# A change to a kernel

A Trainium2 kernel in raw Bass. Each change is traced through the code before it is run; then its result is given, and at the end why.

## The inputs

From the reference program:

~~~python
D_MODEL = 1024
BATCH = 1
SEQ = 1024
DEPTH = 1
HEAD_DIM = 64
FOX_HEADS = 8
DIL_GROUPS = ((128, 1), (512, 4), (2048, 16))
DIL_HEADS_PER_GROUP = 4
DIL_HEADS = DIL_HEADS_PER_GROUP * len(DIL_GROUPS)
D_FF = 4 * D_MODEL
ROPE_THETA = 500000.0
ROPE_DIM = HEAD_DIM // 4
Q_BLOCK = 128
EPS = 1e-6
NEG_INF = -1e30
FOX_W = FOX_HEADS * HEAD_DIM
DIL_W = DIL_HEADS * HEAD_DIM
DIL_OUT_W = DIL_HEADS_PER_GROUP * HEAD_DIM
IN_SPLIT_SIZES = (FOX_W, FOX_W, FOX_W, FOX_HEADS, DIL_W, DIL_W, DIL_W, D_MODEL, D_MODEL)
D_IN = sum(IN_SPLIT_SIZES)
kernel_name = 'hybrid_fox_dilated_gated_block'
_drawn_inputs = setup_inputs
def setup_inputs(seed: int = 0) -> dict:
    key = jax.random.key(seed)
    ks = jax.random.split(key, 12)
    f32 = jnp.float32
    def nrm(k, shape, fan_in):
        return jax.random.normal(k, shape, f32) * (fan_in ** -0.5)
    return {
        'x': jax.random.normal(ks[0], (BATCH, SEQ, D_MODEL), f32),
        'norm_attn_g': 1.0 + 0.02 * jax.random.normal(ks[1], (DEPTH, D_MODEL), f32),
        'w_in': nrm(ks[2], (DEPTH, D_MODEL, D_IN), D_MODEL),
        'b_forget': 2.0 + 0.5 * jax.random.normal(ks[3], (DEPTH, FOX_HEADS), f32),
        'w_branch_a': nrm(ks[4], (DEPTH, FOX_W, D_MODEL), FOX_W),
        'w_branch_b': nrm(ks[5], (DEPTH, DIL_OUT_W, D_MODEL), DIL_OUT_W),
        'w_out': nrm(ks[6], (DEPTH, D_MODEL, D_MODEL), D_MODEL),
        'norm_mlp_g': 1.0 + 0.02 * jax.random.normal(ks[7], (DEPTH, D_MODEL), f32),
        'w_up': nrm(ks[8], (DEPTH, D_MODEL, D_FF), D_MODEL),
        'w_down': nrm(ks[9], (DEPTH, D_FF, D_MODEL), D_FF),
        'norm_final_g': 1.0 + 0.02 * jax.random.normal(ks[10], (D_MODEL,), f32),
    }
def setup_inputs(seed=0):
    import zlib
    import numpy as np
    out = dict(_drawn_inputs(seed))
    spreads = {}
    factors = {'norm_attn_g': 6.822, 'norm_mlp_g': 8.932, 'norm_final_g': 8.483}
    for name, (base, spread) in spreads.items():
        noise = np.random.default_rng([zlib.crc32(name.encode()), seed]).standard_normal(out[name].shape)
        drawn = base * np.exp(spread * noise) if base else spread * noise
        out[name] = __import__('jax').numpy.asarray(drawn.astype(out[name].dtype))
    for name, factor in factors.items():
        out[name] = (out[name] * factor).astype(out[name].dtype)
    return out
~~~

## The kernel

This version passes the check below. Parts that the changes do not touch are left out, as marked.

~~~python
from contextlib import ExitStack
import concourse.bass as bass
from concourse import mybir
ALU = mybir.AluOpType
ACT = mybir.ActivationFunctionType
BF16 = mybir.dt.bfloat16
F32 = mybir.dt.float32
F32R = mybir.dt.float32r
AX_X = mybir.AxisListType.X
P = 128
D = 1024
S = 1024
KC = D // P
HD = 64
HALF = 512
EPS = 1e-6
NEG = -1e30
FOX_HEADS = 8
FOX_W = FOX_HEADS * HD
DILATIONS = (1, 4, 16)
DIL_W = 4 * HD * len(DILATIONS)
COL_FA = 3 * FOX_W
COL_QB = COL_FA + FOX_HEADS
COL_KB = COL_QB + DIL_W
COL_VB = COL_KB + DIL_W
COL_GA = COL_VB + DIL_W
COL_GB = COL_GA + D
QSCALE = float(HD) ** -0.5
FF_BLOCKS = 8
N_DIL = 2 * len(DILATIONS)
N_FOX = FOX_HEADS // 2
N_GATE = KC
CH0 = 1
CH_OUT = CH0 + 3 * (N_DIL + N_FOX + N_GATE)
PRIME = 1
STEPS = 16
MIX = N_DIL + N_FOX
GROUP_STEPS = ((0, 1, 2), (3, 4, 5), (6, 7, 8), (9, 10, 11), (12, 13), (14, 15))
GROUP_OUT = {g[-1] + 1: n for n, g in enumerate(GROUP_STEPS[:5])}
def dil_of(t):
    return DILATIONS[t // 2] if t < N_DIL else None
def column(G):
    t, s = divmod(G, STEPS)
    if t >= N_DIL:
        return G
    return (((t // 2) * 8 + s // 2) * 2 + t % 2) * 2 + s % 2
def key_tiles(t, i):
    dil = dil_of(t)
    if dil is None:
        return [(j, "causal" if j == i else None) for j in range(i + 1)]
    if dil == 16:
        return [(i, "twoblock")]
    if i % (8 // dil) == 0:
        return [(i, "causal")]
    return [(i - 1, "prev"), (i, "causal")]
def tiles_of(G):
    return key_tiles(G // STEPS, G % STEPS // 2)
def units_of(G):
    n = len(tiles_of(G))
    return [(a, min(a + 4, n)) for a in range(0, n, 4)]
def units_before(G):
    return sum(len(units_of(x)) for x in range(G))
def tile_tokens(ap, t, i):
    d = dil_of(t)
    if d in (None, 1):
        return ap[:, i * P:(i + 1) * P]
    v = ap.rearrange("p (l r) -> p r l", r=d)
    if d == 4:
        return v[:, i // 2, (i % 2) * P:(i % 2 + 1) * P]
    return v[:, 2 * i:2 * i + 2, :]
def tile_view(ap, t):
    return ap.rearrange("p (r l) -> p r l", r=2) if dil_of(t) == 16 else ap
def natural(ap, t):
    d = dil_of(t)
    return ap if d in (None, 1) else ap.rearrange("p (l r) -> p r l", r=d)
def ordered(ap, t):
    d = dil_of(t)
    return ap if d in (None, 1) else ap.rearrange("p (r l) -> p r l", r=d)
def after(eng, sem, n):
    if n > 0:
        eng.wait_ge(sem, n)
def build(nc, x, g_attn, w_in, b_forget, w_branch, w_out, g_mlp, w_up, w_down, g_final, rope, out):
# ... lines 83 to 89 left out
    with ExitStack() as ctx:
        def sb(name, shape, dt):
            return ctx.enter_context(nc.sbuf_tensor(name, shape, dt))
        def sem(name):
            return ctx.enter_context(nc.semaphore(name))
# ... lines 95 to 97 left out
        raw = sb("raw", [P, 2, 1024], F32)
        wsp = sb("wsp", [P, 2, 2, 1024], F32R)
# ... lines 100 to 119 left out
        PS = [ctx.enter_context(nc.psum_tensor(f"ps{i}", [P, 1024], F32)) for i in range(4)]
        MASK = {"causal": masks[:, 0, :], "prev": masks[:, 1, :], "twoblock": masks[:, 2, :]}
        k_st = [[work[:, (2 * b + h) * 1024:(2 * b + h + 1) * 1024] for h in range(2)] for b in range(2)]
        v_nat = work[:, 4 * 1024:6 * 1024].rearrange("p (t h s d) -> p t h s d", t=8, h=2, s=2)
# ... lines 124 to 126 left out
        k_raw, v_raw = tmp[:, 4, :], tmp[:, 5, :]
        rope_c, rope_s = tmp[:, 0, :], tmp[:, 1, :]
        psc = [PS[0], PS[1]]
        def psp(u, g):
            return (PS[0] if u <= N_DIL and g % 2 else PS[3])[:, HALF:2 * HALF]
        pso = PS[3][:, 0:HALF]
        lrow = [tmp[0:4, 0, :], tmp[0:4, 1, :], tmp[0:4, 3, :]]
        def q_raw(t):
            return tmp[:, 2 + t % 2, :]
        def probs(G):
            if G < STEPS * N_DIL:
                return tmp[:, 6, (G % 2) * 256:(G % 2 + 1) * 256]
            return tmp[:, G % 2, :]
# ... lines 140 to 144 left out
        def raw_at(n):
            return (raw[:, 1, :], raw[:, 0, :], tmp[:, 2, :], tmp[:, 4, :])[n % 4]
        def wsp_at(n, part):
            return (wsp[:, 1, part, :], wsp[:, 0, part, :], work[:, 8192 + part * 1024:9216 + part * 1024],
                    work[:, 10240 + part * 1024:11264 + part * 1024])[n % 4]
        def loaded_at(n):
            return ((w_in_s[1], 28 + n // 4), (w_in_s[0], 29 + n // 4), (w_in_s[2], 1 + n // 4),
                    (w_in_s[3], 1 + n // 4))[n % 4]
# ... lines 153 to 159 left out
        w_lo = sem("w_lo")
# ... lines 161 to 177 left out
        raw_out = sem("raw_out")
        roped = sem("roped")
        half_done = sem("half_done")
        k_hi = sem("k_hi")
        k_lo = sem("k_lo")
# ... lines 183 to 185 left out
        v_hi = sem("v_hi")
        v_lo = sem("v_lo")
# ... lines 188 to 246 left out
        def _(sp):
            def load_chunk(slot, src, dst=None):
                dst = raw[:, slot, :] if dst is None else dst
                n = src.shape[1] * src.shape[2]
                sp.dma_start(dst[:, 0:n].rearrange("p (k c) -> p k c", k=src.shape[1]), src).then_inc(w_in_s[slot], 16)
# ... lines 252 to 272 left out
            def xcol(m):
                sp.dma_start(tmp[:, 0, :].rearrange("p (t c) -> p t c", t=8),
                             x_t[:, :, bass.ds(m * P, P) if not isinstance(m, int) else slice(m * P, m * P + P)]
                             ).then_inc(xcol_in, 16)
            SLOT = (1, 0, 2, 3)
# ... lines 278 to 282 left out
            for n in range(KC):
# ... lines 284 to 286 left out
                if n + 4 < KC:
                    sp.wait_ge(w_lo, CH_OUT + n + 1)
                    load_chunk(SLOT[n % 4], w_out_v[:, :, (n + 4) * P:(n + 5) * P], raw_at(n + 4))
            with sp.Fori(0, FF_BLOCKS) as b:
                for c in range(8):
                    sp.wait_ge(w_lo, b * 8 + (CH_OUT + KC + c - 4 + 1))
                    if c < 4:
                        src = w_up_v[:, :, bass.ds(b * 512 + c * P, P)]
                    else:
                        src = w_dn_v[:, bass.ds(b * 4, 4), (c - 4) * 256:(c - 3) * 256]
                    load_chunk(SLOT[c % 4], src, raw_at(c))
            sp.wait_ge(w_lo, CH_OUT + KC + 8 * FF_BLOCKS)
            sp.dma_start(tmp[:, 2, :], g_final).then_inc(gfin_in, 16)
            for i in range(8):
# ... lines 301 to 307 left out
            def step(ins):
                n[0] += 1
                ins.then_inc(consts, 1)
            def settle():
                pool.wait_ge(consts, n[0])
# ... lines 313 to 344 left out
        N_CONST = 8 + 5 + 1 + 3 + 2
        @block.tensor
        def _(pe):
            def split_products(ps, w, mv, ks, last_inc=None):
                ins = None
                for half in range(2):
                    cols = slice(half * HALF, (half + 1) * HALF)
                    for k in range(ks):
                        for n, (wp, mp) in enumerate(((0, 0), (0, 1), (1, 0))):
                            ins = pe.matmul(ps[:, cols], w(wp, k), mv(mp, k)[:, cols],
                                            start=(k == 0 and n == 0), stop=(k == ks - 1 and n == 2))
                return ins
            def w_of(c):
                return lambda part, k: wsp[:, c % 2, part, k * P:(k + 1) * P]
            def h_at(part, k):
                return hspl[:, part, k, :]
# ... lines 361 to 372 left out
            pe.wait_ge(xlo, 16)
            pe.wait_ge(w_lo, 1)
            split_products(PS[0], w_of(0), h_at, KC).then_inc(w_used, 1)
            def project(u, g, a, b):
                c = CH0 + 3 * u + g // 2
                cols = slice((g % 2) * HALF, (g % 2 + 1) * HALF)
                if a == 0:
                    after(pe, raw_out, 6 * u + g - (1 if u <= N_DIL and g else 0))
                    pe.wait_ge(w_lo, c + 1)
                for n in range(a, b):
                    k, (wp, mp) = n // 3, ((0, 0), (0, 1), (1, 0))[n % 3]
                    ins = pe.matmul(psp(u, g), wsp[:, c % 2, wp, k * P:(k + 1) * P], hspl[:, mp, k, cols],
                                    start=(n == 0), stop=(n == 23), skip_group_check=True)
                if b == 24:
                    ins.then_inc(w_used if g % 2 else half_done, 1)
            def project_part(G, part):
                t, s = divmod(G, STEPS)
                if t + 1 < MIX:
                    g = next(n for n, steps in enumerate(GROUP_STEPS) if s in steps)
                    per = 24 // len(GROUP_STEPS[g])
                    a = (s - GROUP_STEPS[g][0]) * per
                    project(t + 1, g, a + per * part // 3, a + per * (part + 1) // 3)
            def scores(G):
                t, s = divmod(G, STEPS)
                h = s % 2
                tiles = tiles_of(G)
                if s == 0:
                    pe.wait_ge(k_lo, 2 * t + 2)
                pe.wait_ge(q_lo, 2 * G + 2)
                after(pe, exp_done, G - 1)
                ps = psc[G % 2]
                base = tiles[0][0]
                end = tiles[-1][0] + 1 - base
                for c0 in range(0, end, 4):
                    n = min(4, end - c0)
                    o = ps[:, c0 * P:(c0 + n) * P]
                    kc = slice((base + c0) * P, (base + c0 + n) * P)
                    ops = [(q_st[:, G % 3, 0, :], k_st[t % 2][h][:, kc], o),
                           (q_st[:, G % 3, 1, :], k_st[t % 2][h][:, kc], o)]
                    if t >= N_DIL:
                        ops.append((fsel[:, 2 * (t - N_DIL) + h, :], fbias[:, kc], o))
                    for j, mask in tiles:
                        if mask and c0 <= j - base < c0 + n:
# ... lines 416 to 420 left out
            def transposes(G):
                pe.wait_ge(exp_done, G + 1)
                if G % STEPS == 1:
                    pe.wait_ge(v_lo, 2 * (G // STEPS) + 2)
                for n, (a, b) in enumerate(units_of(G)):
                    u = units_before(G) + n
                    after(pe, pt_lo, u - 1)
                    for k in range(a, b):
                        ins = pe.transpose(PS[2][:, (u % 2) * HALF + (k - a) * P:(u % 2) * HALF + (k - a + 1) * P],
                                           probs(G)[:, k * P:(k + 1) * P], ident[:])
                    ins.then_inc(tr_done, 1)
            def out_transpose(i):
                pe.wait_ge(on_done, 2 * i + 2)
                pe.transpose(pso[:, 256:256 + P], o_nat[:, i % 2, :], ident[:]).then_inc(ot_done, 1)
            def values(G):
                t, s = divmod(G, STEPS)
                tiles = tiles_of(G)
                pe.wait_ge(pt_lo, units_before(G + 1))
                pe.wait_ge(v_lo, 2 * t + 2)
                after(pe, on_done, G)
                after(pe, ote_done, (G - 1) // 2)
# ... lines 442 to 448 left out
            def value_transposes(t):
                pe.wait_ge(raw_out, 6 * t + 6)
                pe.wait_ge(pt_lo, units_before(STEPS * t + 1))
                for i in range(8):
                    ins = pe.transpose(PS[2][:, i * P:(i + 1) * P], v_raw[:, i * P:(i + 1) * P], ident[:])
                    if i % 4 == 3:
                        ins.then_inc(vt_done, 1)
            def mixer_steps(first, last):
                for G in range(first, last + 4):
                    if G < last:
                        scores(G)
                    if G < last:
                        project_part(G, 0)
                    if first <= G - 1 < last:
                        transposes(G - 1)
                    if G < last:
                        project_part(G, 1)
                    if G < last:
                        project_part(G, 2)
                    if G % 2 == 0 and G - 4 >= first:
                        out_transpose((G - 4) // 2)
                    if first <= G - 2 < last:
                        values(G - 2)
                    if G % STEPS == 1 and G < last:
                        value_transposes(G // STEPS)
# ... lines 474 to 480 left out
            pe.wait_ge(ote_done, 8 * N_DIL)
            pe.wait_ge(raw_out, 6 * (N_DIL + 1))
            lse_v = rowsum[:, 0:96].rearrange("p (g i c) -> p g i c", g=3, i=8)
            for g in range(3):
# ... lines 485 to 500 left out
            mixer_steps(STEPS * N_DIL, STEPS * MIX)
            pe.wait_ge(exp_done, STEPS * MIX)
            pe.wait_ge(pt_lo, units_before(STEPS * MIX))
            pe.wait_ge(ote_done, 8 * MIX)
            with pe.Fori(0, N_GATE // 2) as it:
                for n in range(6):
                    m, j = divmod(n, 3)
                    c = CH0 + 3 * MIX + n
                    if j < 2:
                        pe.wait_ge(sig_ok, it * 4 + (2 * m + j) + PRIME)
                        pe.wait_ge(w_lo, it * 6 + (c + 1))
                        split_products(PS[j], w_of(c), h_at, KC).then_inc(w_used, 1)
                    else:
                        pe.wait_ge(br_lo, 6)
                        pe.wait_ge(gmul, it * 4 + 2 * m + PRIME)
                        pe.wait_ge(w_lo, it * 6 + (c + 1))
                        split_products(PS[2], w_of(c), lambda part, k: br_in[:, part, k, :], 4)
                        split_products(PS[3], lambda part, k, c=c: wsp[:, c % 2, part, (4 + k) * P:(5 + k) * P],
# ... lines 519 to 521 left out
            for n in range(KC):
# ... lines 523 to 527 left out
                ins.then_inc(xct_done, 1)
                pe.wait_ge(w_lo, CH_OUT + n + 1)
                if n >= 2:
                    pe.wait_ge(resid, n - 1)
# ... lines 532 to 535 left out
            def mean_square(done):
                for half in range(2):
                    cols = slice(half * HALF, (half + 1) * HALF)
                    ins = pe.matmul(PS[0][:, cols], mean_w[:], tmp[:, 3, cols], start=True, stop=True)
                ins.then_inc(done, 1)
# ... lines 541 to 543 left out
            with pe.Fori(0, FF_BLOCKS) as b:
                for j in range(4):
# ... lines 546 to 550 left out
                    else:
                        pe.wait_ge(u_r, b * 4 + (j - 1) + PRIME)
                    pe.wait_ge(w_lo, b * 8 + (CH_OUT + KC + j + 1))
                    split_products(PS[j % 2], lambda part, k: wsp_at(j, part)[:, k * P:(k + 1) * P], h_at,
                                   KC).then_inc(w_used, 1)
                for m in range(8):
                    if m % 2 == 0:
                        pe.wait_ge(w_lo, b * 8 + (CH_OUT + KC + 4 + m // 2 + 1))
                    if m < 2:
                        pe.wait_ge(dn_add, b * 8 + PRIME)
# ... lines 561 to 584 left out
        def _(act):
# ... lines 586 to 588 left out
            def link(ins):
                chain[0] += 1
                ins.then_inc(achain, 1)
                act.wait_ge(achain, chain[0])
            def split_hi(c, wait=0):
                act.wait_ge(w_in_s[c % 2], 16 * (c // 2 + 1))
                after(act, w_used, c - 1)
                act.copy(wsp[:, c % 2, 0, :], raw[:, c % 2, :]).then_inc(w_hi, 1)
            for half in range(2):
                for i in range(4):
# ... lines 599 to 616 left out
            act.wait_ge(consts, N_CONST)
            act.copy(spread[:], spread_f[:]).then_inc(spread_ok, 1)
            act.wait_ge(fz_ok, 1)
            fz, fe = tmp[0:FOX_HEADS, 0, :], tmp[0:FOX_HEADS, 1, :]
# ... lines 621 to 624 left out
            def group_wait(u, g):
                if g % 2:
                    act.wait_ge(w_used, CH0 + 3 * u + g // 2 + 1)
                else:
                    act.wait_ge(half_done, 3 * u + g // 2 + 1)
            def raw_evacuate(u, g):
                group_wait(u, g)
                if g == 0:
                    after(act, k_lo, 2 * u)
                elif g == 2:
                    after(act, q_lo, 2 * STEPS * (u - 1))
                    act.wait_ge(fbias_ok, 1)
                elif g == 4:
                    after(act, vt_done, 2 * u)
                    if u < N_DIL:
                        act.wait_ge(roped, 8 * u + 8)
                half = g % 2
                if g < 4:
                    dst = (k_raw if g < 2 else q_raw(u))[:, half * HALF:(half + 1) * HALF]
                    src = psp(u, g)
                else:
                    d = dil_of(u) or 1
                    n = HALF // d
                    dst = v_raw.rearrange("p (r l) -> p r l", r=d)[:, :, half * n:(half + 1) * n]
                    src = psp(u, g).rearrange("p (l r) -> p r l", r=d)
                act.copy(dst, src).then_inc(raw_out, 1)
            def k_stack(u):
                act.wait_ge(raw_out, 6 * u + 2)
                if u < N_DIL:
                    act.wait_ge(roped, 8 * u + 4)
                after(act, qk_done, STEPS * (u - 1))
                for h, row in ((0, 0), (1, 64)):
                    act.copy(ordered(k_st[u % 2][h][row:row + 64], u), natural(k_raw[row:row + 64], u)).then_inc(k_hi, 1)
            def q_tile(G):
                t, s = divmod(G, STEPS)
                act.wait_ge(raw_out, 6 * t + 4)
                if t < N_DIL:
                    act.wait_ge(roped, 8 * t + 8)
                after(act, qk_done, G - 2)
                row = 64 * (s % 2)
                for dst in (0, 64):
                    act.activation(tile_view(q_st[dst:dst + 64, G % 3, 0, :], t),
                                   tile_tokens(q_raw(t)[row:row + 64], t, s // 2), ACT.Copy,
                                   scale=QSCALE).then_inc(q_hi, 1)
            def values_hi(t):
                for bank in range(2):
                    act.wait_ge(vt_done, 2 * t + bank + 1)
                    after(act, pv_done, STEPS * t)
                    act.copy(v_nat[:, 4 * bank:4 * bank + 4, :, 0, :],
                             PS[2][:, bank * HALF:(bank + 1) * HALF].rearrange("p (t h d) -> p t h d", t=4, h=2)
                             ).then_inc(v_hi, 1)
            def exps(G):
                n = len(tiles_of(G))
                c = column(G)
                act.wait_ge(max_done, G + 1)
                after(act, tr_done, units_before(G - 1))
                act.activation(probs(G)[:, 0:n * P], psc[G % 2][:, 0:n * P], ACT.Exp,
                               bias=negmax[:, c:c + 1], accum_out=rowsum[:, c:c + 1]).then_inc(exp_done, 1)
            def probs_hi(G):
                for n, (a, b) in enumerate(units_of(G)):
                    u = units_before(G) + n
                    act.wait_ge(tr_done, u + 1)
                    after(act, pv_done, G - 1)
                    act.copy(pt[:, G % 2, 0, a * P:b * P],
                             PS[2][:, (u % 2) * HALF:(u % 2) * HALF + (b - a) * P]).then_inc(pt_hi, 1)
            def out_part(G):
                c = column(G)
                act.wait_ge(pv_done, G + 1)
                act.wait_ge(inv_done, G + 1)
                after(act, on_done, G - 1)
                act.activation(o_part[:, G % 2, :], pso[:, (G % 2) * P + HD:(G % 2 + 1) * P], ACT.Copy,
                               scale=rowinv[:, c:c + 1]).then_inc(op_done, 1)
            def out_store(i):
                act.wait_ge(ot_done, i + 1)
                act.wait_ge(pv_done, min(2 * i + 3, STEPS * (N_DIL if i < 8 * N_DIL else MIX)))
                t, tile = divmod(i, 8)
                if t < N_DIL:
                    dst = tile_tokens(og[:, t // 2, (t % 2) * 1024:(t % 2 + 1) * 1024], t, tile)
                else:
                    dst = keep[:, (t - N_DIL) * 1024 + tile * P:(t - N_DIL) * 1024 + (tile + 1) * P]
                act.copy(dst, tile_view(pso[:, 256:256 + P], t)).then_inc(ote_done, 1)
            def mixer_steps(first, last):
                for G in range(first, last + 4):
                    t, s = divmod(G, STEPS)
                    if s in GROUP_OUT and G < last and t + 1 < MIX:
                        raw_evacuate(t + 1, GROUP_OUT[s])
                    if s == 0 and G > first and t < MIX:
                        raw_evacuate(t, 5)
                    if G % 2 and G - 5 >= first:
                        out_store((G - 5) // 2)
                    if first <= G - 3 < last:
                        out_part(G - 3)
                    if G < last and G + 2 < STEPS * MIX:
                        q_tile(G + 2)
                    if G < last:
                        exps(G)
                    if first <= G - 1 < last:
                        probs_hi(G - 1)
                    if G < last:
                        if s == 1:
                            values_hi(t)
                        if s == 2:
                            split_hi(CH0 + 3 * t + 4)
                        if t + 1 < MIX:
                            if s == 7:
                                split_hi(CH0 + 3 * t + 5)
                            if s == 10:
                                k_stack(t + 1)
                            if s == 13:
                                split_hi(CH0 + 3 * t + 6)
            raw_evacuate(0, 0)
            raw_evacuate(0, 1)
            split_hi(3)
            k_stack(0)
            raw_evacuate(0, 2)
            raw_evacuate(0, 3)
            split_hi(4)
            q_tile(0)
            q_tile(1)
            raw_evacuate(0, 4)
            raw_evacuate(0, 5)
            mixer_steps(0, STEPS * N_DIL)
            act.wait_ge(exp_done, STEPS * N_DIL)
            act.wait_ge(inv_done, STEPS * N_DIL)
            act.activation(rowsum[:, 0:96], rowsum[:, 0:96], ACT.Ln).then_inc(ln_ok, 1)
            act.wait_ge(lsub_ok, 1)
            for g in range(3):
                act.activation(lrow[g], lrow[g], ACT.Exp).then_inc(lexp_ok, 1)
            act.wait_ge(alpha_f, 1)
            act.wait_ge(alpha0, 1)
            for g in range(3):
                act.copy(alpha_st[0:4, g, :], lrow[g]).then_inc(alpha_hi, 1)
            act.wait_ge(comb_ok, 1)
            mixer_steps(STEPS * N_DIL, STEPS * MIX)
            act.wait_ge(pv_done, STEPS * MIX)
            act.wait_ge(ote_done, 8 * MIX)
            for k in range(6):
                src = keep[:, k * 1024:(k + 1) * 1024] if k < 4 else ob[:, (k - 4) * 1024:(k - 3) * 1024]
                act.copy(br_in[:, 0, k, :], src).then_inc(br_hi, 1)
            with act.Fori(0, N_GATE // 2) as it:
                for n in range(6):
# ... lines 766 to 772 left out
                    act.wait_ge(w_used, it * 6 + (c + 1))
                    act.copy(wsp[:, c % 2, 0, :], raw[:, c % 2, :]).then_inc(w_hi, 1)
            act.wait_ge(w_used, CH_OUT)
            for c in range(KC):
                act.wait_ge(mixed_ok, N_GATE + PRIME)
                act.copy(hspl[:, 0, c, :], kp[:, c, :]).then_inc(m_hi, 1)
            def split_hi2(n, b=None):
                loaded, count = loaded_at(n)
                if b is None:
                    act.wait_ge(loaded, 16 * count)
                    act.wait_ge(w_used, CH_OUT + max(n - 3, 0))
                else:
                    act.wait_ge(loaded, b * 32 + 16 * count)
                    act.wait_ge(w_used, b * 8 + (CH_OUT + n - 3))
                act.copy(wsp_at(n, 0), raw_at(n)).then_inc(w_hi, 1)
            split_hi2(2)
            for n in range(KC):
                split_hi2(n + 3)
                act.wait_ge(xct_done, n + 1)
                if n == 0:
                    act.wait_ge(m_lo, KC)
                act.copy(kp[:, n, :], PS[2 + n % 2][:]).then_inc(xres, 1)
                act.wait_ge(resid, n + 1)
                if n >= 1:
# ... lines 797 to 804 left out
            def mlp_block(b, last):
                for j in range(4):
# ... lines 807 to 812 left out
                    act.wait_ge(w_used, b * 8 + (CH_OUT + KC))
                    act.copy(hid[:, 0, j, :], tmp[:, 1, :]).then_inc(u_hi, 1)
                for j in range(4, 8):
                    if not last or j + 3 < 8:
# ... lines 817 to 824 left out
                            act.activation(tmp[:, 0, :], kp[:, m, :], ACT.Square).then_inc(fsq, 1)
            with act.Fori(0, FF_BLOCKS - 1) as b:
                mlp_block(b, False)
            mlp_block(FF_BLOCKS - 1, True)
            act.wait_ge(fmean_out, 1)
            act.activation(xstat[:], xstat[:], ACT.Sqrt).then_inc(froot, 1)
        @block.vector
        def _(dve):
            for primed in (gmul, mixed_ok, u_r, u_lo, dn_add):
                dve.sem_inc(primed, 1)
            chain = [0]
            def link(ins):
                chain[0] += 1
                ins.then_inc(dchain, 1)
                dve.wait_ge(dchain, chain[0])
            def split_lo(c):
                dve.wait_ge(w_hi, c + 1)
                dve.tensor_tensor(wsp[:, c % 2, 1, :], raw[:, c % 2, :], wsp[:, c % 2, 0, :].bitcast(F32),
                                  ALU.subtract).then_inc(w_lo, 1)
            for half in range(2):
                h4 = slice(4 * half, 4 * half + 4)
                dve.wait_ge(x_sq, 4 * half + 4)
                dve.tensor_scalar(xstat[:, h4], xstat[:, h4], 1.0 / D, EPS, ALU.mult, ALU.add).then_inc(x_st, 1)
                dve.wait_ge(x_root, half + 1)
                dve.reciprocal(xrstd[:, h4], xstat[:, h4]).then_inc(x_rs, 1)
                dve.wait_ge(x_rs, half + 1)
                for i in range(4):
                    t = 4 * half + i
                    dve.tensor_scalar(tmp[:, i, :], tmp[:, i, :], xrstd[:, t:t + 1], None, ALU.mult).then_inc(x_scaled, 1)
                if half == 0:
                    split_lo(0)
                else:
                    split_lo(1)
                for c in range(KC):
# ... lines 859 to 862 left out
                    dve.scalar_tensor_tensor(out=hspl[:, 1, c, cols], in0=bank, scalar=ga_g[:, c:c + 1],
                                             in1=hspl[:, 0, c, cols].bitcast(F32), op0=ALU.mult,
                                             op1=ALU.subtract).then_inc(xlo, 1)
            H8 = FOX_HEADS
            fz, fe, fc, fo = (tmp[0:H8, i, :] for i in range(4))
# ... lines 868 to 870 left out
            dve.wait_ge(small_in, 48)
            dve.tensor_scalar(fz, PS[0][0:H8, :], bfor[0:H8, :], None, ALU.add).then_inc(fz_ok, 1)
            link(dve.memset(fo, 1.0))
            dve.wait_ge(fln_ok, 1)
            dve.wait_ge(fz_ok, 1)
            link(dve.scalar_tensor_tensor(out=fz, in0=fz, scalar=0.0, in1=fe, op0=ALU.min, op1=ALU.subtract))
            link(dve.tensor_tensor_scan(fc, fo, fz, 0.0, ALU.mult, ALU.add))
            dve.wait_ge(consts, N_CONST)
            link(dve.tensor_scalar(fbias[0:H8, :], fc, -1.0, None, ALU.mult))
            link(dve.scalar_tensor_tensor(out=fz, in0=fc, scalar=-1.0, in1=fbias[0:H8, :], op0=ALU.mult,
                                          op1=ALU.subtract))
            link(dve.tensor_copy(mid, fz))
            dve.tensor_copy(fbias[32:32 + H8, :], fz)
            link(dve.tensor_tensor(fz, fz, mid, ALU.subtract))
            dve.tensor_copy(fbias[64:64 + H8, :], fz).then_inc(fbias_ok, 1)
            split_lo(2)
            dve.wait_ge(fbias_ok, 1)
            def rotate(u, which, n):
                x = (k_raw, q_raw(u))[which]
                if n == 0:
                    dve.wait_ge(raw_out, 6 * u + 2 * which + 2)
                    dve.wait_ge(rope_in, 16)
                    after(dve, vt_done, 2 * u)
                    swap = list(range(8, 16)) + list(range(8)) + list(range(16, 32))
                    ins = dve.stream_shuffle(v_raw, x, swap)
                else:
                    dve.wait_ge(roped, 8 * u + 4 * which + n)
                    if n == 1:
                        ins = dve.tensor_tensor(x, x, rope_c, ALU.mult)
                    elif n == 2:
                        ins = dve.tensor_tensor(v_raw, v_raw, rope_s, ALU.mult)
                    else:
                        ins = dve.tensor_tensor(x, x, v_raw, ALU.add)
                ins.then_inc(roped, 1)
            def k_stack(u, h):
                row = 64 * h
                dve.wait_ge(k_hi, 2 * u + h + 1)
                dve.tensor_tensor(ordered(k_st[u % 2][h][64 - row:P - row], u), natural(k_raw[row:row + 64], u),
                                  ordered(k_st[u % 2][h][row:row + 64].bitcast(F32), u), ALU.subtract).then_inc(k_lo, 1)
            def q_tile(G):
                t, s = divmod(G, STEPS)
                row = 64 * (s % 2)
                dve.wait_ge(q_hi, 2 * G + 2)
                for dst in (0, 64):
                    dve.scalar_tensor_tensor(out=tile_view(q_st[dst:dst + 64, G % 3, 1, :], t),
                                             in0=tile_tokens(q_raw(t)[row:row + 64], t, s // 2), scalar=QSCALE,
                                             in1=tile_view(q_st[row:row + 64, G % 3, 0, :].bitcast(F32), t),
                                             op0=ALU.mult, op1=ALU.subtract).then_inc(q_lo, 1)
            def values_lo(t):
                for bank in range(2):
                    dve.wait_ge(v_hi, 2 * t + bank + 1)
                    dve.tensor_tensor(v_nat[:, 4 * bank:4 * bank + 4, :, 1, :],
                                      PS[2][:, bank * HALF:(bank + 1) * HALF].rearrange("p (t h d) -> p t h d", t=4, h=2),
                                      v_nat[:, 4 * bank:4 * bank + 4, :, 0, :].bitcast(F32),
                                      ALU.subtract).then_inc(v_lo, 1)
            def maxes(G):
                n = len(tiles_of(G))
                c = column(G)
                dve.wait_ge(qk_done, G + 1)
                dve.tensor_reduce(negmax[:, c:c + 1], psc[G % 2][:, 0:n * P], AX_X, ALU.max,
                                  negate=True).then_inc(max_done, 1)
            def probs_lo(G):
                for n, (a, b) in enumerate(units_of(G)):
                    u = units_before(G) + n
                    dve.wait_ge(pt_hi, u + 1)
                    dve.tensor_tensor(pt[:, G % 2, 1, a * P:b * P],
                                      PS[2][:, (u % 2) * HALF:(u % 2) * HALF + (b - a) * P],
                                      pt[:, G % 2, 0, a * P:b * P].bitcast(F32), ALU.subtract).then_inc(pt_lo, 1)
            def inverses(G):
                c = column(G)
                dve.wait_ge(exp_done, G + 1)
                dve.reciprocal(rowinv[:, c:c + 1], rowsum[:, c:c + 1]).then_inc(inv_done, 1)
            def outs(G):
                i, h = divmod(G, 2)
                c = column(G)
                dve.wait_ge(op_done, G + 1)
                dve.wait_ge(inv_done, G + 1)
                after(dve, ot_done, i - 1)
                dve.scalar_tensor_tensor(out=o_nat[:, i % 2, h * HD:(h + 1) * HD],
                                         in0=pso[:, h * P:h * P + HD], scalar=rowinv[:, c:c + 1],
                                         in1=o_part[:, h, :], op0=ALU.mult, op1=ALU.add).then_inc(on_done, 1)
            def mixer_steps(first, last):
                for G in range(first, last + 3):
                    t, s = divmod(G, STEPS)
                    if first <= G - 3 < last:
                        outs(G - 3)
                    if G < last:
                        maxes(G)
                    if first <= G - 1 < last:
                        probs_lo(G - 1)
                        inverses(G - 1)
                    if G < last and G + 2 < STEPS * MIX:
                        q_tile(G + 2)
                    if G < last:
                        if s == 1:
                            values_lo(t)
                        if s == 2:
                            split_lo(CH0 + 3 * t + 4)
                        if t + 1 < MIX:
                            if s == 7:
                                split_lo(CH0 + 3 * t + 5)
                            if s in (10, 11):
                                k_stack(t + 1, s - 10)
                            if s == 13:
                                split_lo(CH0 + 3 * t + 6)
                            if t + 1 < N_DIL:
                                if 6 <= s < 10:
                                    rotate(t + 1, 0, s - 6)
                                if s in (12, 13):
                                    rotate(t + 1, 1, 2 * (s - 12))
                                    rotate(t + 1, 1, 2 * (s - 12) + 1)
            for n in range(4):
                rotate(0, 0, n)
            split_lo(3)
            k_stack(0, 0)
            k_stack(0, 1)
            for n in range(4):
                rotate(0, 1, n)
            split_lo(4)
            q_tile(0)
            q_tile(1)
            mixer_steps(0, STEPS * N_DIL)
            dve.wait_ge(ln_ok, 1)
            dve.tensor_tensor(rowsum[:, 0:96], rowsum[:, 0:96], negmax[:, 0:96], ALU.subtract).then_inc(lse_ok, 1)
            for g, dil in enumerate(DILATIONS):
                dve.wait_ge(lt_done, g + 1)
                dst, src = lrow[g], PS[2 + g % 2][0:4, :]
                if dil > 1:
                    dst = dst.rearrange("p (l r) -> p r l", r=dil)
                    src = src.rearrange("p (r l) -> p r l", r=dil)
                dve.tensor_copy(dst, src).then_inc(lt_out, 1)
            dve.wait_ge(lt_out, 3)
            top = tmp[0:4, 6, :]
# ... lines 1004 to 1016 left out
            for g in range(3):
                dve.wait_ge(alpha_hi, g + 1)
                dve.tensor_tensor(alpha_st[32:36, g, :], lrow[g], alpha_st[0:4, g, :].bitcast(F32),
                                  ALU.subtract).then_inc(alpha_ok, 1)
            dve.wait_ge(ote_done, 8 * N_DIL)
            for n in range(6):
# ... lines 1023 to 1025 left out
                one = dst if g == 0 else tmp[:, 6, :]
                dve.tensor_tensor(one, PS[n % 2][:], og[:, g, pair * 1024:(pair + 1) * 1024], ALU.mult).then_inc(spr_out, 1)
                dve.wait_ge(spr_out, n + 1)
                if g > 0:
# ... lines 1030 to 1035 left out
            for k in range(6):
                src = keep[:, k * 1024:(k + 1) * 1024] if k < 4 else ob[:, (k - 4) * 1024:(k - 3) * 1024]
                dve.wait_ge(br_hi, k + 1)
                dve.tensor_tensor(br_in[:, 1, k, :], src, br_in[:, 0, k, :].bitcast(F32), ALU.subtract).then_inc(br_lo, 1)
            with dve.Fori(0, N_GATE // 2) as it:
                for n in range(6):
                    m, j = divmod(n, 3)
                    c = CH0 + 3 * MIX + n
                    if j == 2:
                        dve.wait_ge(w_used, it * 6 + (c + 1))
                        for a in range(2):
                            dve.wait_ge(sig_ok, it * 4 + (2 * m + a + 1) + PRIME)
                            dve.tensor_tensor(tmp[:, a, :], tmp[:, a, :], PS[2 + a][:], ALU.mult).then_inc(gmul, 1)
                        dve.wait_ge(gmul, it * 4 + (2 * m + 2) + PRIME)
                        dve.tensor_tensor(keep[:, bass.ds(it * 2048 + m * 1024, 1024)], tmp[:, 0, :], tmp[:, 1, :],
                                          ALU.add).then_inc(mixed_ok, 1)
                    dve.wait_ge(w_hi, it * 6 + (c + 3))
                    dve.tensor_tensor(wsp[:, c % 2, 1, :], raw[:, c % 2, :], wsp[:, c % 2, 0, :].bitcast(F32),
                                      ALU.subtract).then_inc(w_lo, 1)
            dve.wait_ge(mixed_ok, N_GATE + PRIME)
            for c in range(KC):
                dve.wait_ge(m_hi, c + 1)
                dve.tensor_tensor(hspl[:, 1, c, :], kp[:, c, :], hspl[:, 0, c, :].bitcast(F32), ALU.subtract).then_inc(m_lo, 1)
            def split_lo2(n, b=0):
                dve.wait_ge(w_hi, b * 8 + (CH_OUT + n + 1))
                dve.tensor_tensor(wsp_at(n, 1), raw_at(n), wsp_at(n, 0).bitcast(F32), ALU.subtract).then_inc(w_lo, 1)
            dve.memset(tmp[:, 3, :], 0.0).then_inc(acc_ok, 1)
            split_lo2(2)
            for n in range(KC):
                split_lo2(n + 3)
                dve.wait_ge(w_used, CH_OUT + n + 1)
                dve.wait_ge(xres, n + 1)
                dve.tensor_tensor(kp[:, n, :], kp[:, n, :], PS[n % 2][:], ALU.add).then_inc(resid, 1)
                dve.wait_ge(sq_ok, n + 1)
                dve.wait_ge(acc_ok, n + 1)
                dve.tensor_tensor(tmp[:, 3, :], tmp[:, 3, :], tmp[:, 1, :], ALU.add).then_inc(acc_ok, 1)
            for c in range(KC):
                dve.wait_ge(h_hi, c + 1)
                dve.scalar_tensor_tensor(out=hspl[:, 1, c, :], in0=kp[:, c, :], scalar=gm_g[:, c:c + 1],
                                         in1=hspl[:, 0, c, :].bitcast(F32), op0=ALU.mult,
                                         op1=ALU.subtract).then_inc(h_lo, 1)
            dve.wait_ge(mean_out, 1)
            dve.reciprocal(tmp[:, 3, :], tmp[:, 1, :]).then_inc(rstd_ok, 1)
            dve.wait_ge(rstd_ok, 1)
            def mlp_block(b, last):
                for j in range(4):
# ... lines 1082 to 1084 left out
                    dve.scalar_tensor_tensor(out=tmp[:, 0, :], in0=PS[j % 2][:], scalar=0.0, in1=tmp[:, 3, :],
                                             op0=ALU.max, op1=ALU.mult).then_inc(u_r, 1)
                    dve.wait_ge(u_hi, b * 4 + (j + 1))
                    dve.tensor_tensor(hid[:, 1, j, :], tmp[:, 1, :], hid[:, 0, j, :].bitcast(F32),
                                      ALU.subtract).then_inc(u_lo, 1)
                if last:
                    link(dve.memset(tmp[:, 3, :], 0.0))
                for j in range(4, 8):
                    if not last or j + 3 < 8:
                        split_lo2(KC + j + 3, b)
                    for m in (2 * j - 8, 2 * j - 7):
                        if m % 2:
                            dve.wait_ge(w_used, b * 8 + (CH_OUT + KC + 4 + m // 2 + 1))
                        else:
                            dve.wait_ge(dn_even, b * 4 + (m // 2 + 1))
                        dve.tensor_tensor(kp[:, m, :], kp[:, m, :], PS[2 + m % 2][:], ALU.add).then_inc(dn_add, 1)
                        if last:
                            dve.wait_ge(fsq, m + 1)
# ... lines 1103 to 1120 left out
def kernel(**inputs):
# ... lines 1122 to 1125 left out
    half = HD // 8
# ... lines 1127 to 1149 left out
    args = [nc.dram_tensor(f"in_{k}", a.shape, mybir.dt.from_np(a.dtype), kind="ExternalInput").ap()
            for k, a in arrays.items()]
    out = nc.dram_tensor("out_y", (S, D), F32, kind="ExternalOutput").ap()
# ... lines 1153 to 1156 left out
~~~

## The check

Each version is built for the chip and then run in the instruction-level simulator with its race detector on. The run must end, and the outputs must be finite and agree with the reference within bounds. A version can fail by a data race, a semaphore race, a deadlock, NaN or inf, wrong values, a read of memory that it has not written, or a refusal by the build. The simulator fills memory that was never written with NaN and refuses most reads of bytes that still belong to an earlier tile.

## Change 1, to the kernel above

~~~diff
--- before.py
+++ after.py
@@ -36,6 +36,8 @@
 STEPS = 16
 MIX = N_DIL + N_FOX
 GROUP_STEPS = ((0, 1, 2), (3, 4, 5), (6, 7, 8), (9, 10, 11), (12, 13), (14, 15))
+ROTATE_OPS = {3: (0,), 4: (1,), 5: (2, 3), 6: (4, 5), 7: (6, 7), 9: (8,), 10: (9,), 11: (10, 11),
+              12: (12, 13), 13: (14, 15)}
 GROUP_OUT = {g[-1] + 1: n for n, g in enumerate(GROUP_STEPS[:5])}
 def dil_of(t):
     return DILATIONS[t // 2] if t < N_DIL else None
@@ -396,8 +398,8 @@
                 t, s = divmod(G, STEPS)
                 h = s % 2
                 tiles = tiles_of(G)
-                if s == 0:
-                    pe.wait_ge(k_lo, 2 * t + 2)
+                if s < 2:
+                    pe.wait_ge(k_lo, 2 * t + s + 1)
                 pe.wait_ge(q_lo, 2 * G + 2)
                 after(pe, exp_done, G - 1)
                 ps = psc[G % 2]
@@ -637,7 +639,7 @@
                 elif g == 4:
                     after(act, vt_done, 2 * u)
                     if u < N_DIL:
-                        act.wait_ge(roped, 8 * u + 8)
+                        act.wait_ge(roped, 16 * u + 16)
                 half = g % 2
                 if g < 4:
                     dst = (k_raw if g < 2 else q_raw(u))[:, half * HALF:(half + 1) * HALF]
@@ -648,18 +650,18 @@
                     dst = v_raw.rearrange("p (r l) -> p r l", r=d)[:, :, half * n:(half + 1) * n]
                     src = psp(u, g).rearrange("p (l r) -> p r l", r=d)
                 act.copy(dst, src).then_inc(raw_out, 1)
-            def k_stack(u):
+            def k_stack(u, h):
                 act.wait_ge(raw_out, 6 * u + 2)
                 if u < N_DIL:
-                    act.wait_ge(roped, 8 * u + 4)
+                    act.wait_ge(roped, 16 * u + 8)
                 after(act, qk_done, STEPS * (u - 1))
-                for h, row in ((0, 0), (1, 64)):
-                    act.copy(ordered(k_st[u % 2][h][row:row + 64], u), natural(k_raw[row:row + 64], u)).then_inc(k_hi, 1)
+                row = 64 * h
+                act.copy(ordered(k_st[u % 2][h][row:row + 64], u), natural(k_raw[row:row + 64], u)).then_inc(k_hi, 1)
             def q_tile(G):
                 t, s = divmod(G, STEPS)
                 act.wait_ge(raw_out, 6 * t + 4)
                 if t < N_DIL:
-                    act.wait_ge(roped, 8 * t + 8)
+                    act.wait_ge(roped, 16 * t + 16)
                 after(act, qk_done, G - 2)
                 row = 64 * (s % 2)
                 for dst in (0, 64):
@@ -728,14 +730,15 @@
                         if t + 1 < MIX:
                             if s == 7:
                                 split_hi(CH0 + 3 * t + 5)
-                            if s == 10:
-                                k_stack(t + 1)
+                            if s in (8, 9):
+                                k_stack(t + 1, s - 8)
                             if s == 13:
                                 split_hi(CH0 + 3 * t + 6)
             raw_evacuate(0, 0)
             raw_evacuate(0, 1)
             split_hi(3)
-            k_stack(0)
+            k_stack(0, 0)
+            k_stack(0, 1)
             raw_evacuate(0, 2)
             raw_evacuate(0, 3)
             split_hi(4)
@@ -837,10 +840,13 @@
                 chain[0] += 1
                 ins.then_inc(dchain, 1)
                 dve.wait_ge(dchain, chain[0])
-            def split_lo(c):
+            def split_lo(c, half=None):
+                cols = slice(0, 1024) if half is None else slice(half * HALF, (half + 1) * HALF)
                 dve.wait_ge(w_hi, c + 1)
-                dve.tensor_tensor(wsp[:, c % 2, 1, :], raw[:, c % 2, :], wsp[:, c % 2, 0, :].bitcast(F32),
-                                  ALU.subtract).then_inc(w_lo, 1)
+                ins = dve.tensor_tensor(wsp[:, c % 2, 1, cols], raw[:, c % 2, cols],
+                                        wsp[:, c % 2, 0, cols].bitcast(F32), ALU.subtract)
+                if half != 0:
+                    ins.then_inc(w_lo, 1)
             for half in range(2):
                 h4 = slice(4 * half, 4 * half + 4)
                 dve.wait_ge(x_sq, 4 * half + 4)
@@ -885,22 +891,24 @@
             dve.tensor_copy(fbias[64:64 + H8, :], fz).then_inc(fbias_ok, 1)
             split_lo(2)
             dve.wait_ge(fbias_ok, 1)
-            def rotate(u, which, n):
-                x = (k_raw, q_raw(u))[which]
+            def rotate(u, which, half, n):
+                cols = slice(half * HALF, (half + 1) * HALF)
+                x = (k_raw, q_raw(u))[which][:, cols]
+                other = v_raw[:, cols]
                 if n == 0:
-                    dve.wait_ge(raw_out, 6 * u + 2 * which + 2)
+                    dve.wait_ge(raw_out, 6 * u + 2 * which + half + 1)
                     dve.wait_ge(rope_in, 16)
                     after(dve, vt_done, 2 * u)
                     swap = list(range(8, 16)) + list(range(8)) + list(range(16, 32))
-                    ins = dve.stream_shuffle(v_raw, x, swap)
+                    ins = dve.stream_shuffle(other, x, swap)
                 else:
-                    dve.wait_ge(roped, 8 * u + 4 * which + n)
+                    dve.wait_ge(roped, 16 * u + 8 * which + 4 * half + n)
                     if n == 1:
-                        ins = dve.tensor_tensor(x, x, rope_c, ALU.mult)
+                        ins = dve.tensor_tensor(x, x, rope_c[:, cols], ALU.mult)
                     elif n == 2:
-                        ins = dve.tensor_tensor(v_raw, v_raw, rope_s, ALU.mult)
+                        ins = dve.tensor_tensor(other, other, rope_s[:, cols], ALU.mult)
                     else:
-                        ins = dve.tensor_tensor(x, x, v_raw, ALU.add)
+                        ins = dve.tensor_tensor(x, x, other, ALU.add)
                 ins.then_inc(roped, 1)
             def k_stack(u, h):
                 row = 64 * h
@@ -949,43 +957,45 @@
                 dve.scalar_tensor_tensor(out=o_nat[:, i % 2, h * HD:(h + 1) * HD],
                                          in0=pso[:, h * P:h * P + HD], scalar=rowinv[:, c:c + 1],
                                          in1=o_part[:, h, :], op0=ALU.mult, op1=ALU.add).then_inc(on_done, 1)
+            def side_work(G):
+                t, s = divmod(G, STEPS)
+                u = t + 1
+                jobs = []
+                for s0, s1, c in ((3, 4, 3 * t + 4), (8, 10, 3 * t + 5), (14, 14, 3 * t + 6)):
+                    if u < MIX or s0 == 3:
+                        jobs += [lambda c=c: split_lo(CH0 + c, 0)] if s == s0 else []
+                        jobs += [lambda c=c: split_lo(CH0 + c, 1)] if s == s1 else []
+                if u < MIX and s in (9, 15):
+                    jobs.append(lambda: k_stack(u, (s - 9) // 6))
+                if u < N_DIL:
+                    jobs += [lambda n=n: rotate(u, n // 8, n // 4 % 2, n % 4) for n in ROTATE_OPS.get(s, ())]
+                return jobs
             def mixer_steps(first, last):
                 for G in range(first, last + 3):
                     t, s = divmod(G, STEPS)
                     if first <= G - 3 < last:
                         outs(G - 3)
+                    jobs = side_work(G) if G < last else []
                     if G < last:
                         maxes(G)
+                    for job in jobs[:1]:
+                        job()
                     if first <= G - 1 < last:
                         probs_lo(G - 1)
                         inverses(G - 1)
                     if G < last and G + 2 < STEPS * MIX:
                         q_tile(G + 2)
-                    if G < last:
-                        if s == 1:
-                            values_lo(t)
-                        if s == 2:
-                            split_lo(CH0 + 3 * t + 4)
-                        if t + 1 < MIX:
-                            if s == 7:
-                                split_lo(CH0 + 3 * t + 5)
-                            if s in (10, 11):
-                                k_stack(t + 1, s - 10)
-                            if s == 13:
-                                split_lo(CH0 + 3 * t + 6)
-                            if t + 1 < N_DIL:
-                                if 6 <= s < 10:
-                                    rotate(t + 1, 0, s - 6)
-                                if s in (12, 13):
-                                    rotate(t + 1, 1, 2 * (s - 12))
-                                    rotate(t + 1, 1, 2 * (s - 12) + 1)
-            for n in range(4):
-                rotate(0, 0, n)
+                    if s == 1 and G < last:
+                        values_lo(t)
+                    for job in jobs[1:]:
+                        job()
+            for n in range(8):
+                rotate(0, 0, n // 4, n % 4)
             split_lo(3)
             k_stack(0, 0)
             k_stack(0, 1)
-            for n in range(4):
-                rotate(0, 1, n)
+            for n in range(8):
+                rotate(0, 1, n // 4, n % 4)
             split_lo(4)
             q_tile(0)
             q_tile(1)
~~~

### Trace

1. Hunks in order.
   - `ROTATE_OPS` is a new step table with entries for s=3..7 and 9..13.
   - PE `scores`: at s=0 the `k_lo` wait becomes 2t+1, and s=1 gains 2t+2.
   - ACT `raw_evacuate`, `k_stack` and `q_tile`: `roped` thresholds double. ACT `k_stack` handles one head per call, at s=8 and 9 (both heads were at 10).
   - DVE `split_lo` takes a half. Half 0 does not increment `w_lo`.
   - DVE `rotate` works on 512 columns of `k_raw`/`q_raw`, `v_raw` and the rope tables.
   - DVE `side_work` replaces the old block. One job runs before `probs_lo`, the rest after. The prologue runs eight operations each for K and Q.

2. The table gives ops 0,1,(2,3),(4,5),(6,7) for s=3..7, then 8,9,(10,11),(12,13),(14,15) for s=9..13. That is sixteen operations in order. `n // 8, n // 4 % 2, n % 4` yields which, half and sub-op. Op n waits `16*u + 8*which + 4*half + n`, which is the count of all earlier ops. For u=1, op 5 waits 16+4+1=21, after ops 0 to 4 of u=1. Sub-op 0 has no `roped` wait, but every increment comes from the DVE queue, strict FIFO by the Trainium skill's TensorE page, so no foreign increment can fill the count. The counts close.

3. Can a rotate start before its half arrives? `GROUP_OUT` is {3:0, 6:1, 9:2, 12:3, 14:4}. Op 0 waits `raw_out` 6u+1 (ACT s=3), op 4 waits 6u+2 (s=6), op 8 waits 6u+3 (s=9), op 12 waits 6u+4 (s=12). Evacuation of half 1 writes columns 512:1024 while half 0 rotates in 0:512, so they are disjoint.

4. `v_raw` is the swap scratch. Ops 0 and 4 wait `vt_done` 2u, set by the value transposes of u-1 at PE s=1, so PE has finished reading. Does op 8 overwrite scratch that op 3 still reads? Op 8 needs `raw_out` 6u+3. ACT issues that copy after `k_stack(u, 0)`, which waited `roped` 16u+8, so all K ops are complete. In the prologue ACT does both `k_stack` calls before `raw_evacuate(0, 2)`, giving the same chain. Evacuation g=4 overwrites `v_raw` after `roped` 16u+16, reached at DVE s=13. g=5 follows it on ACT.

5. K stacking: ACT at s=8 waits `roped` 16u+8, and DVE finishes op 7 at s=7. DVE `k_stack(u,0)` runs at s=9 and waits `k_hi` 2u+1. `(s - 9) // 6` gives head 1 at s=15, waiting `k_hi` 2u+2 from ACT s=9. Is `k_raw` overwritten before s=15? The next evacuation g=0 is at s=3 of the next t and waits `k_lo` 2(u+1), which includes head 1 of u. ACT overwrites `k_st[u % 2]` only after `qk_done` 16(u-1), all scores of u-2.

6. Does `scores` read head 1 too early? It uses `k_st[t % 2][h]` with h = s%2. At t=1, s=0 it waits `k_lo` 3, head 0 of u=1. At s=1 it waits 4, head 1. Later s values follow on PE. At t=0 the counts are 1 and 2, from the prologue. The left-out rest of `scores` shows nothing here; the printed operands use h only. Closed.

7. Weight splits. Half 1 alone increments `w_lo`. Half 0 was issued earlier on strict-FIFO DVE, several instructions before at s=3/4 and 8/10, directly before at s=14. Can the increment fire with half 0 unfinished? The Vector page says a following op does not start until the pipe empties, so half 0 is finished before half 1. That covers PE reads of `wsp` and the DMA reload of `raw`. Neither half reads what the other wrote.

8. Chunk counts: for t=0 chunks 5, 6, 7 complete at s=4, 10, 14. PE needs 5 at s=6, 6 at s=12, 7 at t=1, s=0. ACT creates the high parts at s=2, 7, 13, before DVE s=3, 8, 14. ACT itself needs the reload of chunk c-2: chunk 7 at s=13 needs `w_lo` of 5 (s=4), chunk 6 at s=7 needs 4 (prologue), and next t's chunk 8 at s=2 needs 6 (s=10). The SP lines are left out. For t=9, `u < MIX or s0 == 3` leaves only c=31, so chunk 32, as before.

9. Deadlock: jobs before `probs_lo` are the risk. At s=12, op 12 waits for ACT's evacuation g=3 at the head of ACT step 12, while DVE withholds `probs_lo(11)`. The evacuation needs PE group 3, finished in PE step 11. That step's `transposes(10)` needs `exp_done` 11 and `pt_lo` only through tile 8. ACT step 11 runs `out_part(8)`, `exps(11)` and `probs_hi(10)`, which need `inv_done` 9, `max_done` 12 and `tr_done` through 10. All come from DVE steps up to 11 or PE step 11. Nothing there needs `probs_lo(11)`, so no cycle.

10. The same test at s=6 (op 4 first) has evacuation g=1 needing PE group 1, steps 3 to 5, and ACT step 5. It closes. At s=9 `k_stack(u,0)` needs ACT s=8, whose last needs are `roped` from DVE s=7 and `tr_done` for tile 7. At s=14 the split needs ACT s=13, which needs `w_used` of the group 3 chunk. At s=3 and 8 the split needs ACT s=2 and 7. No job asks for ACT work behind the withheld `probs_lo`.

11. Q readiness: ACT step 14 does `q_tile(G + 2)` for the next t and waits `roped` 16u+16, finished at DVE s=13. That DVE step needs `q_hi` only from ACT step 13. `q_raw(u)` is reused from u-2 after `q_lo` 32(u-1). Prologue DVE runs eight K ops, `split_lo(3)`, two stacks, eight Q ops and `split_lo(4)`, matching ACT's order.

12. Operands: the shuffle and multiplies are SBUF [128, 512] slices with equal start partitions, and the swap acts on partitions, so halving columns keeps values. Lambdas bind `n=n` and `c=c`; u and s are fixed per call. Jobs are empty for G >= last.

13. Forecast: no failure found. The riskiest new access is the early head-0 score read of `k_st`, closed by `pe.wait_ge(k_lo, 2 * t + s + 1)`. Next is the early op 12, closed by step 9. The residual risk is a left-out line that counts `roped` or `w_lo`.

Verdict before the run: it passes the check (chance of passing: 90 in 100).

### Result

The version passed the check.

## Why change 1 passed

A near version deadlocked:

~~~text
DeadlockException: Deadlock detected!
simulate(): machine quiescent with 35 timeline(s) still parked — deadlock:
  core 0 I-10613: parked on SemWait { wait: SyncWait { sync_type: semaphore, id: 139, ant_name: Some("v_hi"), wait_mode: sem_ge_imm, wait_value: Some(1), wait_reg: None }, receive_overhead_ns: 7 }
  core 0 I-352: parked on SemWait { wait: SyncWait { sync_type: semaphore, id: 148, ant_name: Some("pv_done"), wait_mode: sem_ge_imm, wait_value: Some(96), wait_reg: None }, receive_overhead_ns: 35 }
[cut]
~~~

From that version to this one:

~~~diff
--- before.py
+++ after.py
@@ -925,10 +925,11 @@
                                              in1=tile_view(q_st[row:row + 64, G % 3, 0, :].bitcast(F32), t),
                                              op0=ALU.mult, op1=ALU.subtract).then_inc(q_lo, 1)
-            def values_lo(t, bank):
-                dve.wait_ge(v_hi, 2 * t + bank + 1)
-                dve.tensor_tensor(v_nat[:, 4 * bank:4 * bank + 4, :, 1, :],
-                                  PS[2][:, bank * HALF:(bank + 1) * HALF].rearrange("p (t h d) -> p t h d", t=4, h=2),
-                                  v_nat[:, 4 * bank:4 * bank + 4, :, 0, :].bitcast(F32),
-                                  ALU.subtract).then_inc(v_lo, 1)
+            def values_lo(t):
+                for bank in range(2):
+                    dve.wait_ge(v_hi, 2 * t + bank + 1)
+                    dve.tensor_tensor(v_nat[:, 4 * bank:4 * bank + 4, :, 1, :],
+                                      PS[2][:, bank * HALF:(bank + 1) * HALF].rearrange("p (t h d) -> p t h d", t=4, h=2),
+                                      v_nat[:, 4 * bank:4 * bank + 4, :, 0, :].bitcast(F32),
+                                      ALU.subtract).then_inc(v_lo, 1)
             def maxes(G):
                 n = len(tiles_of(G))
@@ -961,6 +962,4 @@
                 u = t + 1
                 jobs = []
-                if s == 1:
-                    jobs += [lambda: values_lo(t, 0), lambda: values_lo(t, 1)]
                 for s0, s1, c in ((3, 4, 3 * t + 4), (8, 10, 3 * t + 5), (14, 14, 3 * t + 6)):
                     if u < MIX or s0 == 3:
@@ -987,4 +986,6 @@
                     if G < last and G + 2 < STEPS * MIX:
                         q_tile(G + 2)
+                    if s == 1 and G < last:
+                        values_lo(t)
                     for job in jobs[1:]:
                         job()
~~~

The weakest place is `for job in jobs[:1]`, which now runs ahead of `probs_lo(G - 1)`. A job put there must not need anything that `probs_lo(G - 1)` releases.

`values_lo` does need it. It waits on `v_hi`, which ACT gives in `values_hi(t)` only after `vt_done`. PE raises `vt_done` in `value_transposes`, behind `pe.wait_ge(pt_lo, units_before(STEPS * t + 1))`. At t=0 that is `pt_lo` 1, raised by `probs_lo(0)` in DVE's step G=1.

The near version made `values_lo(t, 0)` the first job at s=1. DVE then waited for `v_hi` 1 before issuing `probs_lo(0)`, PE waited for `pt_lo` 1, and ACT waited for `vt_done` 1. The message's parked wait, `v_hi` with value 1, is that DVE wait; the other links follow from the code.

This version puts `if s == 1 and G < last: values_lo(t)` after `probs_lo(G - 1)`, and at s=1 the job list is empty. The early jobs that remain need only work that does not wait for the withheld `probs_lo`. The rule comes from the code: each engine meets its waits in program order.

On a chip. No chip run of this version is shown, and a pass in the simulator leaves that open.

The trace in hindsight. The forecast was right. Steps 9 and 10 decided it: they test early jobs against the withheld `probs_lo`. They never test `values_lo` at s=1, the position that the near version broke.

Step 7 is false in "directly before at s=14": half 0 is `jobs[:1]`, and `probs_lo`, `inverses` and `q_tile` stand between it and half 1. It is also false in "does not start until the pipe empties, so half 0 is finished before half 1": the Trainium skill's VectorE page calls DRAIN a gap, not a data-visibility fence, and says that an op that is not held starts earlier.

Step 8 rested partly on left-out SP loads. The pass settles its doubt and the one in step 13 for the checker.

To carry over. When work on an in-order engine is moved ahead of an operation that releases another engine, follow the moved work's wait back through every engine. If the chain reaches the operation now behind it, the kernel deadlocks.
